# Moving the GpSimd share of the weight splitting and of the RWKV read/tail products onto the Vector engine

A Trainium2 kernel in raw Bass, reviewed for correctness before it was run.

## The reference

~~~python
import math
import jax, jax.numpy as jnp
from jax import lax
import numpy as np
D_MODEL = 1024
BATCH = 1
SEQ = 256
DEPTH = 1
MIX_WIDTH = D_MODEL
HEAD_DIM = 64
RWKV_WIDTH = MIX_WIDTH // 2
RWKV_HEADS = RWKV_WIDTH // HEAD_DIM
MOBA_WIDTH = MIX_WIDTH - RWKV_WIDTH
MOBA_HEADS = MOBA_WIDTH // HEAD_DIM
DECAY_LORA = 64
ICLR_LORA = 64
GATE_LORA = 128
DECAY_SCALE = math.exp(-0.5)
GN_EPS = 64e-5
MOBA_BLOCK = 256
MOBA_TOPK = 3
MOBA_Q_CHUNK = 32
MEM_LEN = 256
XATTN_HEADS = 4
XATTN_HEAD_DIM = D_MODEL // XATTN_HEADS
D_FF = 4 * D_MODEL
NORM_EPS = 1e-6
RWKV_IN = 3 * RWKV_WIDTH + DECAY_LORA + ICLR_LORA + GATE_LORA
MOBA_IN = 3 * MOBA_WIDTH
IN_WIDTH = RWKV_IN + MOBA_IN
kernel_name = "hymba_rwkv7_moba_xattn_sqrelu"
def rms_norm(x, g):
    xf = x.astype(jnp.float32)
    y = xf * lax.rsqrt(jnp.mean(xf * xf, axis=-1, keepdims=True) + NORM_EPS)
    return y * g.astype(jnp.float32)
def rwkv7_time_mix(z, mu, w0, w_up, a0, a_up, g_up, k_k, k_a, r_k, ln_w, ln_b):
    z = z.astype(jnp.float32)
    B, T, _ = z.shape
    H, N = RWKV_HEADS, HEAD_DIM
    z_prev = jnp.pad(z, ((0, 0), (1, 0), (0, 0)))[:, :-1]
    z = z + (z_prev - z) * mu
    r, k, v, wd, ad, gd = jnp.split(
        z, [RWKV_WIDTH, 2 * RWKV_WIDTH, 3 * RWKV_WIDTH,
            3 * RWKV_WIDTH + DECAY_LORA, 3 * RWKV_WIDTH + DECAY_LORA + ICLR_LORA], axis=-1)
    decay = jnp.exp(-DECAY_SCALE * jax.nn.sigmoid(w0 + jnp.tanh(wd) @ w_up))
    a = jax.nn.sigmoid(a0 + ad @ a_up)
    g = jax.nn.sigmoid(gd) @ g_up
    kk = k * k_k
    k = k * (1.0 + (a - 1.0) * k_a)
    hd = lambda t: t.reshape(B, T, H, N)
    r, k, v, decay, a, kk = hd(r), hd(k), hd(v), hd(decay), hd(a), hd(kk)
    kk = kk / jnp.maximum(jnp.sqrt(jnp.sum(kk * kk, axis=-1, keepdims=True)), 1e-12)
    def step(S, inp):
        r_t, w_t, k_t, v_t, kk_t, a_t = inp
        sa = jnp.einsum('bhvk,bhk->bhv', S, -kk_t)
        S = (S * w_t[:, :, None, :] + sa[..., None] * (kk_t * a_t)[:, :, None, :]
             + v_t[..., None] * k_t[:, :, None, :])
        y = jnp.einsum('bhvk,bhk->bhv', S, r_t)
        return S, y
    tm = lambda t: jnp.swapaxes(t, 0, 1)
    S0 = jnp.zeros((B, H, N, N), jnp.float32)
    _, ys = lax.scan(step, S0, (tm(r), tm(decay), tm(k), tm(v), tm(kk), tm(a)))
    y = tm(ys)
    m = jnp.mean(y, axis=-1, keepdims=True)
    var = jnp.mean((y - m) ** 2, axis=-1, keepdims=True)
    y = ((y - m) * lax.rsqrt(var + GN_EPS)).reshape(B, T, RWKV_WIDTH) * ln_w + ln_b
    bonus = jnp.sum(r * k * r_k, axis=-1, keepdims=True) * v
    return (y + bonus.reshape(B, T, RWKV_WIDTH)) * g
def moba_attention(q, k, v):
    B, T, _ = q.shape
    H, D, BLK, QC = MOBA_HEADS, HEAD_DIM, MOBA_BLOCK, MOBA_Q_CHUNK
    Tp = ((T + BLK - 1) // BLK) * BLK
    nb = Tp // BLK
    nc = Tp // QC
    pad = lambda t: jnp.pad(t, ((0, 0), (0, Tp - T), (0, 0))).reshape(B, Tp, H, D).transpose(0, 2, 1, 3)
    q, k, v = pad(q), pad(k), pad(v)
    kb = k.reshape(B, H, nb, BLK, D)
    vb = v.reshape(B, H, nb, BLK, D)
    kmean = jnp.mean(kb.astype(jnp.float32), axis=3)
    gate = jnp.einsum('bhtd,bhnd->bhtn', q.astype(jnp.float32), kmean)
    own = jnp.arange(Tp) // BLK
    past = jnp.arange(nb)[None, :] < own[:, None]
    gate = jnp.where(past, gate, -jnp.inf)
    n_sel = min(MOBA_TOPK, nb)
    _, idx = lax.top_k(gate, n_sel)
    valid = idx < own[None, None, :, None]
    scale = HEAD_DIM ** -0.5
    chunk = lambda t: jnp.moveaxis(t.reshape(B, H, nc, QC, *t.shape[3:]), 2, 0)
    gather = jax.vmap(jax.vmap(lambda t, i: t[i]))
    def attend(args):
        c, q_c, idx_c, val_c = args
        q0 = c * QC
        ob = q0 // BLK
        k_own = lax.dynamic_index_in_dim(kb, ob, axis=2, keepdims=False)
        v_own = lax.dynamic_index_in_dim(vb, ob, axis=2, keepdims=False)
        k_sel = gather(kb, idx_c)
        v_sel = gather(vb, idx_c)
        s_sel = jnp.einsum('bhqd,bhqnkd->bhqnk', q_c, k_sel).astype(jnp.float32) * scale
        s_sel = jnp.where(val_c[..., None], s_sel, -jnp.inf).reshape(B, H, QC, n_sel * BLK)
        s_own = jnp.einsum('bhqd,bhkd->bhqk', q_c, k_own).astype(jnp.float32) * scale
        qpos = q0 + jnp.arange(QC)
        kpos = ob * BLK + jnp.arange(BLK)
        s_own = jnp.where(kpos[None, :] <= qpos[:, None], s_own, -jnp.inf)
        p = jax.nn.softmax(jnp.concatenate([s_sel, s_own], axis=-1), axis=-1)
        p_sel = p[..., :n_sel * BLK].reshape(B, H, QC, n_sel, BLK)
        p_own = p[..., n_sel * BLK:]
        return (jnp.einsum('bhqnk,bhqnkd->bhqd', p_sel, v_sel.astype(jnp.float32))
                + jnp.einsum('bhqk,bhkd->bhqd', p_own, v_own.astype(jnp.float32)))
    outs = lax.map(attend, (jnp.arange(nc), chunk(q), chunk(idx), chunk(valid)))
    out = jnp.moveaxis(outs, 0, 2).reshape(B, H, Tp, D)[:, :, :T]
    return out.transpose(0, 2, 1, 3).reshape(B, T, MOBA_WIDTH)
def memory_cross_attention(u, m, w_q, w_kv, w_o):
    B, T, _ = u.shape
    q = (u @ w_q).reshape(B, T, XATTN_HEADS, XATTN_HEAD_DIM)
    k, v = jnp.split(m @ w_kv, 2, axis=-1)
    k = k.reshape(B, MEM_LEN, XATTN_HEADS, XATTN_HEAD_DIM)
    v = v.reshape(B, MEM_LEN, XATTN_HEADS, XATTN_HEAD_DIM)
    s = jnp.einsum('bthd,bmhd->bhtm', q, k).astype(jnp.float32) * (XATTN_HEAD_DIM ** -0.5)
    p = jax.nn.softmax(s, axis=-1)
    o = jnp.einsum('bhtm,bmhd->bthd', p, v.astype(jnp.float32)).reshape(B, T, D_MODEL)
    return o @ w_o
def setup_inputs(seed: int = 0) -> dict:
    key = jax.random.key(seed)
    ks = jax.random.split(key, 26)
    L = DEPTH
    f32 = jnp.float32
    nrm = lambda k, shape, s: jax.random.normal(k, shape, f32) * s
    return {
        "x": nrm(ks[0], (BATCH, SEQ, D_MODEL), 1.0),
        "mem": nrm(ks[1], (BATCH, MEM_LEN, D_MODEL), 1.0),
        "norm_mix": 1.0 + nrm(ks[2], (L, D_MODEL), 0.02),
        "w_in": nrm(ks[3], (L, D_MODEL, IN_WIDTH), D_MODEL ** -0.5),
        "rwkv_mu": jax.random.uniform(ks[4], (L, RWKV_IN), f32),
        "rwkv_w0": jax.random.uniform(ks[5], (L, RWKV_WIDTH), f32, -3.0, 1.0),
        "rwkv_w_up": nrm(ks[6], (L, DECAY_LORA, RWKV_WIDTH), 0.1 * DECAY_LORA ** -0.5),
        "rwkv_a0": nrm(ks[7], (L, RWKV_WIDTH), 0.1),
        "rwkv_a_up": nrm(ks[8], (L, ICLR_LORA, RWKV_WIDTH), 0.1 * ICLR_LORA ** -0.5),
        "rwkv_g_up": nrm(ks[9], (L, GATE_LORA, RWKV_WIDTH), GATE_LORA ** -0.5),
        "rwkv_k_k": 0.85 + nrm(ks[10], (L, RWKV_WIDTH), 0.02),
        "rwkv_k_a": 1.0 + nrm(ks[11], (L, RWKV_WIDTH), 0.02),
        "rwkv_r_k": nrm(ks[12], (L, RWKV_HEADS, HEAD_DIM), 0.1),
        "rwkv_ln_w": 1.0 + nrm(ks[13], (L, RWKV_WIDTH), 0.02),
        "rwkv_ln_b": nrm(ks[14], (L, RWKV_WIDTH), 0.01),
        "w_mix_out": nrm(ks[15], (L, MIX_WIDTH, D_MODEL), MIX_WIDTH ** -0.5),
        "norm_xattn": 1.0 + nrm(ks[16], (L, D_MODEL), 0.02),
        "norm_mem": 1.0 + nrm(ks[17], (L, D_MODEL), 0.02),
        "w_xq": nrm(ks[18], (L, D_MODEL, D_MODEL), D_MODEL ** -0.5),
        "w_xkv": nrm(ks[19], (L, D_MODEL, 2 * D_MODEL), D_MODEL ** -0.5),
        "w_xo": nrm(ks[20], (L, D_MODEL, D_MODEL), D_MODEL ** -0.5),
        "norm_ffn": 1.0 + nrm(ks[21], (L, D_MODEL), 0.02),
        "w_ff1": nrm(ks[22], (L, D_MODEL, D_FF), D_MODEL ** -0.5),
        "w_ff2": nrm(ks[23], (L, D_FF, D_MODEL), D_FF ** -0.5),
        "norm_final": 1.0 + nrm(ks[24], (D_MODEL,), 0.02),
    }
def reference(x, mem, norm_mix, w_in, rwkv_mu, rwkv_w0, rwkv_w_up, rwkv_a0, rwkv_a_up,
              rwkv_g_up, rwkv_k_k, rwkv_k_a, rwkv_r_k, rwkv_ln_w, rwkv_ln_b, w_mix_out,
              norm_xattn, norm_mem, w_xq, w_xkv, w_xo, norm_ffn, w_ff1, w_ff2, norm_final):
    h = x.astype(jnp.float32)
    for l in range(DEPTH):
        u = rms_norm(h, norm_mix[l])
        z = u @ w_in[l]
        y_rwkv = rwkv7_time_mix(z[..., :RWKV_IN], rwkv_mu[l], rwkv_w0[l], rwkv_w_up[l],
                                rwkv_a0[l], rwkv_a_up[l], rwkv_g_up[l], rwkv_k_k[l],
                                rwkv_k_a[l], rwkv_r_k[l], rwkv_ln_w[l], rwkv_ln_b[l])
        q, k, v = jnp.split(z[..., RWKV_IN:], 3, axis=-1)
        y_moba = moba_attention(q, k, v)
        h = h + jnp.concatenate([y_rwkv, y_moba], axis=-1) @ w_mix_out[l]
        h = h + memory_cross_attention(rms_norm(h, norm_xattn[l]), rms_norm(mem, norm_mem[l]),
                                       w_xq[l], w_xkv[l], w_xo[l])
        a = jnp.square(jax.nn.relu(rms_norm(h, norm_ffn[l]) @ w_ff1[l]))
        h = h + a @ w_ff2[l]
    return rms_norm(h, norm_final).astype(x.dtype)
_drawn_inputs = setup_inputs
def setup_inputs(seed=0):
    import zlib
    import numpy as np
    out = dict(_drawn_inputs(seed))
    spreads = {}
    factors = {'norm_mix': 3.729,
     'rwkv_w_up': 8.0,
     'rwkv_a0': 3.055,
     'rwkv_a_up': 3.557,
     'rwkv_k_k': 200.0,
     'rwkv_k_a': 6.699,
     'rwkv_ln_w': 49.143,
     'rwkv_ln_b': 172.425,
     'norm_xattn': 8.0,
     'norm_mem': 8.0,
     'norm_ffn': 16.98,
     'norm_final': 23.547}
    for name, (base, spread) in spreads.items():
        noise = np.random.default_rng([zlib.crc32(name.encode()), seed]).standard_normal(out[name].shape)
        drawn = base * np.exp(spread * noise) if base else spread * noise
        out[name] = __import__('jax').numpy.asarray(drawn.astype(out[name].dtype))
    for name, factor in factors.items():
        out[name] = (out[name] * factor).astype(out[name].dtype)
    return out
~~~

## The kernel before

This version passed the check below.

Parts that the change does not touch are left out, as marked.

~~~python
import math
from contextlib import ExitStack
import concourse.bass as bass
from concourse import mybir
D, T, M = 1024, 256, 256
KT = D // 128
RW, NH, HD = 512, 8, 64
NP = RW // 128
CH, BLK = 32, 16
NCH = T // CH
NG = 4
DECAY = math.exp(-0.5)
GN_EPS, NORM_EPS = 64e-5, 1e-6
XH, XD = 4, 256
NF = 8
NT = T // 128
NRAW, NSPLIT = 3, 3
NEG = -1e30
PARAMS = [("norm_mix", 8), ("norm_mem", 8), ("norm_xattn", 8), ("norm_ffn", 8), ("norm_final", 8),
          ("rwkv_mu", 14), ("rwkv_w0", 4), ("rwkv_a0", 4), ("rwkv_k_k", 4), ("rwkv_k_a", 4),
          ("rwkv_r_k", 4), ("rwkv_ln_w", 4), ("rwkv_ln_b", 4)]
ROW = {}
for _n, _c in PARAMS:
    ROW[_n] = sum(c for _, c in ROW.values()), _c
NROW = sum(c for _, c in PARAMS)
# ... lines 26 to 42 left out
UNITS = units()
OUTS = []
# ... lines 45 to 47 left out
OUT_OF_HALF = {_s: _o for _o, _x in enumerate(OUTS) for _s in range(_x[1], _x[2] + 1)}
FIRST = {_x[3]: _o for _o, _x in reversed(list(enumerate(OUTS)))}
KIND = {_x[3]: [_o for _o, _y in enumerate(OUTS) if _y[3] == _x[3]] for _x in OUTS}
LAST = {_x[3]: _o for _o, _x in enumerate(OUTS)}
QUARTERS = []
# ... lines 53 to 56 left out
                     ((0, 0), (2, 0), (0, 1), (1, 0), (1, 1), (2, 1), (3, 0), (3, 1))]
    elif UNITS[_u][0] in ("mv", "xv"):
        QUARTERS += [(2 * _u + _i, _p) for _p in range(2) for _i in range(2)]
    elif _u == len(UNITS) - 1:
        QUARTERS += [(2 * _u + _i, _p) for _p in range(2) for _i in range(2)]
    elif UNITS[_u][4] != 1 or _late is None:
        QUARTERS += [(2 * _u + _i, _p) for _i in range(2) for _p in range(2)]
BEGUN, DONE = {}, {}
for _q, (_s, _) in enumerate(QUARTERS):
    BEGUN.setdefault(_s, _q)
    DONE[_s] = _q
ENDS = {DONE[_x[2]]: _o for _o, _x in enumerate(OUTS)}
AFTER = {_q + 1: _o for _q, _o in ENDS.items()}
def nth(o):
    return sum(x[3] == OUTS[o][3] for x in OUTS[:o])
POOL_SPLITS = [*range(3, 12, 2), *range(21, 2 * OUTS[FIRST["mix"]][0], 2)]
def rests(s):
    pool = sum(x <= s for x in POOL_SPLITS)
    return s + 1 - pool, pool
FILL_START = 3
FILL_EARLY = 3, 2, 1, 1, 4, 1, 1, 0, 0, 1, 0, 2, 1, 2, 3, 3, 3, 2
FILL_GROUP = ((1, 1, 0, 1, 1, 1, 0, 1, 1, 1),
              (2, 1, 1, 1, 1, 1, 2, 1, 1, 1),
              (0, 0, 0, 1, 1, 1, 0, 0, 0, 0),
              (3, 0, 0, 1, 0, 1, 1, 0, 0, 1))
FILL_PHI = 1, 1
FILL_STATE = 0, 1, 2, 1, 1, 2, 1
FILL_END = 2, 1, 1, 0, 0
FILL_MIX = 1, 0, 1, 0
FILL_CROSS = (1, 3, 0, 1), (2, 1, 1, 1), (1, 2, 1, 1), (0, 1, 1, 1), (1, 1, 0, 0)
def in_order(do):
    step = [0]
    def moba():
        i, part = divmod(step[0], 3)
# ... lines 91 to 166 left out
PHASE = {_x[3]: 2 * (_x[2] + 1) for _x in OUTS}
# ... lines 168 to 194 left out
def build(nc, io, out):
    f32, f32r = mybir.dt.float32, mybir.dt.float32r
    ALU, ACT, AX = mybir.AluOpType, mybir.ActivationFunctionType, mybir.AxisListType
    ctx = ExitStack()
    with ctx:
        def sb(name, shape, dt=f32):
            return ctx.enter_context(nc.sbuf_tensor(name, shape, dt))
        def sem(name):
            return ctx.enter_context(nc.semaphore(name))
# ... lines 204 to 228 left out
        AR = sb("AR", [128, NP, NT, 2, 128])
        btok = sb("btok", [128, NT, RW])
        U = sb("U", [128, 2 * NH, 128])
        X = sb("X", [128, 4, 512])
# ... lines 233 to 252 left out
        PHI = flat(X[:, :, :])[:, 0:6 * 256].rearrange("p (c h k) -> p c h k", c=6, h=NP)
# ... lines 254 to 257 left out
        gate_up = AR[:, 0, :, :, :].rearrange("p n a t -> p (n a t)")
        xqT = zT[:, 0:8, :]
        sq_out = neu[:, :, :, :].rearrange("p a b c -> p (a b c)")[:, 0:D]
        diagonal = [x.rearrange("p (n c) -> p n c", n=NT) for x in (prob[:, 1, :], probT[:, 0, :])]
        square, square_sum = s1[:, 0:2, :], s2[:, 0:2, :]
        h_tok, ostage = xval, by_token(xkey[:, :, :])
        gain_out, hid_sq = flat(s0[:, :, :]), flat(s3[:, :, :]).rearrange("p (n c) -> p n c", n=2)
        fin = sb("fin", [128, 10])
        r_sq, sq_sum, first_sum, root = fin[:, 0:2], fin[:, 2:6], fin[:, 6:8], fin[:, 8:10]
        bank = [ctx.enter_context(nc.psum_tensor(f"bank{i}", [128, 512], f32)) for i in range(8)]
        B, dense_bank = bank[0:6], bank[6:8]
        out_acc = [[bank[2 * n + j] for j in range(2)] for n in range(NT)]
        raw_in = [sem(f"raw_in{i}") for i in range(NRAW)]
        x_in, mem_in, mix_in = [sem("x_in0"), sem("x_in1")], sem("mem_in"), sem("mix_in")
        act_sums, act_root, dve_diag, pe_spread_rms = sem("act_sums"), sem("act_root"), sem("dve_diag"), sem("pe_spread_rms")
        dve_copy, act_rest, act_factor, pool_tails, pool_R = sem("dve_copy"), sem("act_rest"), sem("act_factor"), sem("pool_tails"), sem("pool_R")
        params_in, lora_in, gate_in, out_done = sem("params_in"), sem("lora_in"), sem("gate_in"), sem("out_done")
        hi_done, lo_done, pool_lo, dense_mm, out_taken = sem("hi_done"), sem("lo_done"), sem("pool_lo"), sem("dense_mm"), sem("out_taken")
        pool_const, pool_link, act_link, dve_link = sem("pool_const"), sem("pool_link"), sem("act_link"), sem("dve_link")
        pe_params, dve_params = sem("pe_params"), sem("dve_params")
        pe_load, act_op, dve_op = sem("pe_load"), sem("act_op"), sem("dve_op")
        pe_square, pool_square = sem("pe_square"), sem("pool_square")
        act_rms, dve_rms = sem("act_rms"), sem("dve_rms")
        act_hidden, dve_hidden = sem("act_hidden"), sem("dve_hidden")
        dve_shift, act_gates, pe_lora, act_lora = sem("dve_shift"), sem("act_gates"), sem("pe_lora"), sem("act_lora")
        dve_sums, act_exp = sem("dve_sums"), sem("act_exp")
        act_kk, pe_kk, dve_kk, act_kkroot, dve_kkinv = sem("act_kk"), sem("pe_kk"), sem("dve_kk"), sem("act_kkroot"), sem("dve_kkinv")
        pe_spread, dve_kk_all, dve_A, dve_B = sem("pe_spread"), sem("dve_kk_all"), sem("dve_A"), sem("dve_B")
        dve_keys, dve_reads = sem("dve_keys"), sem("dve_reads")
        pe_bonus, dve_bonus = sem("pe_bonus"), sem("dve_bonus")
        pe_btok, act_btok, dve_ktok, pe_vtok, act_vtok = sem("pe_btok"), sem("act_btok"), sem("dve_ktok"), sem("pe_vtok"), sem("act_vtok")
        pe_mats, dve_mats, pe_nmat, dve_nmat = sem("pe_mats"), sem("dve_mats"), sem("pe_nmat"), sem("dve_nmat")
        pe_pow2, act_pow2, dve_pow2 = sem("pe_pow2"), sem("act_pow2"), sem("dve_pow2")
# ... lines 291 to 322 left out
        def tokens_of(n):
            return slice(128 * n, 128 * n + 128)
        def split_views(s):
            u, i = divmod(s, 2)
            k = 8
# ... lines 328 to 338 left out
            return {"x": 0, "mem": 4, "mix": 8, "xo": 12}[what] + j
        def load_bank(m, q):
            return B[q] if m == 0 else B[4 + q % 2]
        block = ctx.enter_context(nc.Block())
        @block.sync
        def _(sp):
            sp.dma_start(prow[0:8, :], io["norm_mix"].rearrange("l (r p) -> (l r) p", p=128)).then_inc(mix_in, 16)
            x = io["x"].rearrange("b (n p) d -> p (b n) d", p=128)
            for half in range(2):
                c = slice(512 * half, 512 * half + 512)
                sp.dma_start(stage[0][:, :, c], x[:, :, c]).then_inc(x_in[half], 16)
            def load_unit(u):
                what, src, r, c, _ = UNITS[u]
                if u >= NRAW:
                    sp.wait_ge(hi_done, 2 * (u - NRAW) + 2)
                    by_dve, by_pool = rests(2 * (u - NRAW) + 1)
                    sp.wait_ge(lo_done, by_dve)
                    if by_pool:
                        sp.wait_ge(pool_lo, by_pool)
                w = io[src].rearrange("l (k p) n -> p (l k) n", p=128)
                k, n = (4, 512) if what == "f2" else (8, 256)
                sp.dma_start(raw[:, u % NRAW, :].rearrange("p (k c) -> p k c", k=k),
                             w[:, r:r + k, c:c + n]).then_inc(raw_in[u % NRAW], 16)
            load_unit(0)
            for name, (r, c) in ROW.items():
                if name != "norm_mix":
                    v = io[name]
                    v = v.rearrange("l h d -> (l h d)") if len(v.shape) == 3 else \
                        v.rearrange("l d -> (l d)") if len(v.shape) == 2 else v
                    sp.dma_start(prow[r:r + c, :], v.rearrange("(r p) -> r p", p=128)).then_inc(params_in, 16)
            sp.dma_start(lora_up[0:64, :], io["rwkv_w_up"].rearrange("l r c -> (l r) c")).then_inc(lora_in, 16)
            sp.dma_start(lora_up[64:128, :], io["rwkv_a_up"].rearrange("l r c -> (l r) c")).then_inc(lora_in, 16)
            sp.dma_start(stage[1], io["mem"].rearrange("b (n p) d -> p (b n) d", p=128)).then_inc(mem_in, 16)
            for u in range(1, len(UNITS)):
                load_unit(u)
                if u == len(UNITS) - 8:
                    sp.wait_ge(dve_gate, 4)
                    sp.dma_start(gain_out, io["norm_final"].unsqueeze(0).to_broadcast([128, D])).then_inc(gain_in, 16)
            o = out.rearrange("b (n p) d -> p (b n) d", p=128)
            for n in range(NT):
                for j, done in enumerate((act_final, dve_final)):
                    c = slice(512 * j, 512 * j + 512)
                    sp.wait_ge(done, n + 1)
                    sp.dma_start(o[:, n, c], ostage[:, n, c]).then_inc(out_done, 16)
            sp.wait_ge(out_done, 64)
        @block.gpsimd
        def _(pool):
            n = [0]
            def link(ins):
                n[0] += 1
                ins.then_inc(pool_link, 1)
                pool.wait_ge(pool_link, n[0])
            def select(ap, pattern, base, cm, op=ALU.is_ge, fill=0.0):
                link(nc.gpsimd.affine_select(out=ap, in_=ap, compare_op=op, fill=fill, base=base,
# ... lines 393 to 395 left out
            nc.gpsimd.memset(eps[:, 0:1], NORM_EPS)
            nc.gpsimd.memset(ones[:, :], 1.0 / D).then_inc(pool_const, 1)
            for t, v in ((hblock, 1.0 / HD), (maskX, 1.0), (mask_d, 1.0), (mask_n, 1.0), (ind, 1.0), (indT, 1.0),
                         (causal, 0.0)):
# ... lines 400 to 407 left out
            select(ind[:, :, :], [[-128, NP], [HD, 8]], HD - 1, -1)
            it = indT[:, :, :].rearrange("j n (b k) -> j n b k", b=2)
            select(it, [[-2, NP], [-1, 2], [0, HD]], 0, 1, ALU.is_equal)
            for part in range(4):
                m = maskX[:, part, :]
                select(m, [[1, 128]], 0 if part % 2 else -1, -1)
                select(m.rearrange("p (c r) -> p c r", r=CH), [[-CH, 128 // CH], [0, CH]], 0, 1)
            for m, sign in ((mask_d, -1), (mask_n, 1)):
                select(m[:, :], [[-sign, 128]], -1, sign)
                mb = m[:, :].rearrange("p (c r) -> p c r", r=BLK)
                select(mb, [[-BLK, 128 // BLK], [0, BLK]], 0, 1)
                select(mb, [[BLK, 128 // BLK], [0, BLK]], BLK - 1, -1)
            link(nc.gpsimd.tensor_tensor(maskX[:, 0, :], maskX[:, 0, :], mask_d[:, :], ALU.subtract))
            nc.gpsimd.affine_select(out=causal[:, :, :], in_=causal[:, :, :], compare_op=ALU.is_ge, fill=NEG, base=0,
                                    pattern=[[128, NT], [-1, 256]], channel_multiplier=1).then_inc(pool_const, 1)
            def split_lo(s):
                pool.wait_ge(hi_done, s + 1)
                r, view = split_views(s)
                nc.gpsimd.tensor_tensor(view(w_lo), r, view(w_hi).bitcast(f32), ALU.subtract).then_inc(pool_lo, 1)
            for s in POOL_SPLITS[:5]:
                split_lo(s)
            pool.wait_ge(dve_A, 1)
            pool.wait_ge(dve_shift, 5)
            nc.gpsimd.tensor_tensor(AR[:, :, :, 1, :].rearrange("p a n t -> p (a n) t"),
                                    zT[:, 0:4, :].rearrange("p a (n t) -> p (a n) t", n=NT),
                                    s2[:, :, :].rearrange("p a (n t) -> p (a n) t", n=NT), ALU.mult).then_inc(pool_R, 1)
            pool.wait_ge(dve_keys, 1)
            at_end = pend[:, :, :].rearrange("p a c -> p (a c)").unsqueeze(2).to_broadcast([128, NP * NCH, CH])
            nc.gpsimd.tensor_tensor(s0[:, :, :].rearrange("p a (c t) -> p (a c) t", t=CH),
                                    s3[:, :, :].rearrange("p a (c t) -> p (a c) t", t=CH), at_end, ALU.mult)
            nc.gpsimd.tensor_tensor(s1[:, :, :].rearrange("p a (c t) -> p (a c) t", t=CH),
                                    s4[:, :, :].rearrange("p a (c t) -> p (a c) t", t=CH), at_end, ALU.mult)\
                .then_inc(pool_tails, 1)
            for s in POOL_SPLITS[5:]:
                split_lo(s)
            pool.wait_ge(dve_q, NG)
            pool.dma_start(gate_up, io["rwkv_g_up"].rearrange("l r c -> (l r) c")).then_inc(gate_in, 16)
            for count, what in enumerate(("mix", "xo")):
                for j in range(4):
                    pool.wait_ge(out_taken, FIRST[what] + j + 1)
                    if j == 0 and count:
                        pool.wait_ge(pe_square, 1)
                    h = hT[:, 2 * j:2 * j + 2, :]
                    if j == 0:
                        link(nc.gpsimd.tensor_tensor(square_sum, h, h, ALU.mult))
                        continue
                    link(nc.gpsimd.tensor_tensor(square, h, h, ALU.mult))
                    last = nc.gpsimd.tensor_tensor(square_sum, square_sum, square, ALU.add)
                    if j < 3:
                        link(last)
                last.then_inc(pool_square, 1)
        @block.tensor
        def _(pe):
            mm, turn_op = nc.tensor.matmul, nc.tensor.transpose
            pe.wait_ge(pool_const, 1)
            at = [0]
            def quarter(q):
                s, part = QUARTERS[q]
                what, _, r, _, _ = UNITS[s // 2]
                if q == BEGUN[s]:
                    o = OUT_OF_HALF.get(s, 0)
                    if what != "f2" and s == OUTS[o][1] and o >= 2:
                        pe.wait_ge(out_taken, o - 1)
                    pe.wait_ge(hi_done, s + 1)
                    by_dve, by_pool = rests(s)
                    if s in POOL_SPLITS:
                        pe.wait_ge(pool_lo, by_pool)
                    else:
                        pe.wait_ge(lo_done, by_dve)
                _, view = split_views(s)
                wh, wl = view(w_hi), view(w_lo)
                if what == "f2":
                    down(q, s, part, wh, wl)
                    return
                o = OUT_OF_HALF[s]
                which = 1 if what in ("xk", "xv", "xo") else 0
                opening = o - FIRST[what] <= (what in ("xo", "f1")) and s == OUTS[o][1]
                if what == "mix" and q == BEGUN[s] and s == OUTS[FIRST[what]][1]:
                    pe.wait_ge(dve_values, NH)
                b = dense_bank[o % 2]
                if what in ("mv", "xv"):
                    dst = b[:, 256 * part:256 * part + 256]
                    for k in range(4):
                        xk = 4 * (s % 2) + k
# ... lines 492 to 495 left out
                    if q == DONE[s]:
                        last.then_inc(dense_mm, 1)
                    return
                dst = b[:, (s % 2) * T:(s % 2) * T + T]
                for k in range(4 * part, 4 * part + 4):
# ... lines 501 to 505 left out
                    if opening and what in ("z", "xk", "xq", "f1") and k % 2 == 0:
                        pe.wait_ge(dve_op, op_no({"z": "x", "xk": "mem", "xq": "mix", "f1": "xo"}[what], k // 2) + 1)
                    mm(dst, wh[:, k, :], op_hi[which][:, k, :], start=first, stop=False)
                    mm(dst, wh[:, k, :], op_lo[which][:, k, :], start=False, stop=False)
                    last = mm(dst, wl[:, k, :], op_hi[which][:, k, :], start=False, stop=final)
                if q == DONE[s]:
                    last.then_inc(dense_mm, 1)
            def down(q, s, n, wh, wl):
                _, _, r, _, j = UNITS[s // 2]
# ... lines 515 to 527 left out
                elif q == DONE[s]:
                    last.then_inc(dense_mm, 1)
            def dense(n):
                for q in range(at[0], at[0] + n):
# ... lines 532 to 534 left out
            def residual(i):
                n, j = divmod(i, 2)
                if i == 0:
                    pe.wait_ge(out_taken, LAST["xo"] + 1)
                    pe.wait_ge(dve_rms, 4)
                if i >= 2:
# ... lines 541 to 544 left out
            def params(part):
# ... lines 546 to 548 left out
                else:
                    pe.wait_ge(params_in, 16 * (len(PARAMS) - 1))
                    pe.wait_ge(dve_params, 1)
                    turn_op(B[4][:, 0:NROW], prow[0:NROW, :], ident[0:NROW, 0:NROW]).then_inc(pe_params, 1)
# ... lines 553 to 605 left out
            def by_pair(banks, lhs, rhs, signal):
                for p in range(NP):
                    last = mm(B[banks[p // 2]][:, (p % 2) * T:(p % 2) * T + T], lhs(p), rhs(p), start=True, stop=True)
                last.then_inc(signal, 1)
            def key_sums():
                pe.wait_ge(pool_const, 2)
                pe.wait_ge(act_kk, 1)
                pe.wait_ge(act_lora, 1)
                head_sums(s4, pe_kk)
            def keys(step):
                if step:
                    return
                pe.wait_ge(dve_kkinv, 1)
                by_pair((1, 2), lambda p: indT[:, p, :], lambda p: hsum[:, :], pe_spread)
            def tokens():
                pe.wait_ge(pool_tails, 1)
                pe.wait_ge(dve_kk_all, 1)
                for src, b in ((s0, 0), (s1, 2)):
                    for n in range(NT):
                        for p in range(NP):
                            last = turn_op(B[b + n][:, tokens_of(p)], src[:, p, tokens_of(n)], ident[:, :])
                last.then_inc(pe_btok, 1)
            def bonus():
                pe.wait_ge(dve_shift, 7)
                pe.wait_ge(act_btok, 1)
                pe.wait_ge(dve_ktok, 1)
                for n in range(NT):
                    for p in range(NP):
                        last = turn_op(B[1 + n][:, tokens_of(p)], zT[:, 8 + p, tokens_of(n)], ident[:, :])
                last.then_inc(pe_vtok, 1)
                pe.wait_ge(dve_reads, 1)
# ... lines 637 to 746 left out
            def states_out():
                pe.wait_ge(dve_state, NCH - 2)
                for h in range(NH):
                    for c in range(1, NCH):
# ... lines 751 to 766 left out
            def scores(who, h):
                if who == "x":
                    pe.wait_ge(out_taken, FIRST["xq"] + h + 1)
                elif h == 0:
                    pe.wait_ge(out_taken, FIRST["mq"] + 4)
                no = head_no(who, h)
                if no:
# ... lines 774 to 822 left out
        def _(act):
# ... lines 824 to 875 left out
            def take(o):
                n = nth(o)
                act.wait_ge(dense_mm, OUTS[o][2] + 1)
                if n >= 2:
                    act.wait_ge(dve_hidden, n - 1)
                op(tmp[:, n % 2, :], dense_bank[o % 2][:, :], ACT.Relu).then_inc(out_taken, 1)
            def load(m, q):
                n = 4 * m + q
                if m == 0:
                    act.wait_ge(dve_copy, q + 1)
                    if q == 0:
                        act.wait_ge(dve_params, 1)
# ... lines 888 to 911 left out
            def rms(i):
# ... lines 913 to 915 left out
                act.wait_ge(pe_square, i - 1)
                act.wait_ge(out_taken, FIRST["mix"] + 4)
                op(rinv[:, 0, :], B[5][:, 0:T], ACT.Sqrt, bias=eps[:, 0:1]).then_inc(act_rms, 1)
            def gates():
                act.wait_ge(dve_shift, 1)
                op(zT[:, 13, :], zT[:, 13, :], ACT.Sigmoid)
                op(zT[0:64, 12, :], zT[0:64, 12, :], ACT.Tanh).then_inc(act_gates, 1)
            def rates():
                act.wait_ge(pe_lora, 1)
# ... lines 925 to 929 left out
            def decays():
                act.wait_ge(dve_sums, 1)
                op(s2[:, :, :], s1[:, :, :], ACT.Exp, scale=-DECAY)
                op(s0[:, :, :], s0[:, :, :], ACT.Exp, scale=-DECAY)
                op(s1[:, :, :], s1[:, :, :], ACT.Exp, scale=DECAY).then_inc(act_exp, 1)
            def key_sums():
                act.wait_ge(dve_shift, 3)
                for p in range(NP):
                    last = op(s4[:, p, :], zT[:, 4 + p, :], ACT.Square, scale=gain("rwkv_k_k", p))
# ... lines 939 to 942 left out
            def keys(step):
                if step == 2:
                    act.wait_ge(dve_A, 1)
                    for p in range(NP):
                        last = op(s0[:, p, :], s3[:, p, :], ACT.Identity, scale=gain("rwkv_k_a", p), bias=one_k_a[:, p:p + 1])
                    last.then_inc(act_factor, 1)
            def tokens():
                act.wait_ge(pe_btok, 1)
# ... lines 951 to 976 left out
            def outq(g):
                act.wait_ge(pe_outq, g + 1)
                n, p = g // 2, 2 * (g % 2)
                op(s0[:, p:p + 2, tokens_of(n)], pair(B[2][:, 0:256]), ACT.Copy).then_inc(act_out, 1)
            def phi(half):
                if half == 0:
# ... lines 983 to 989 left out
            def deviation():
                act.wait_ge(dve_center, 1)
                op(s1[:, :, :], s0[:, :, :], ACT.Square).then_inc(act_dev, 1)
                act.wait_ge(pe_var, 1)
                op(hsum[:, :], B[0][0:8, 0:T], ACT.Sqrt, scale=1.0 / HD, bias=eps[0:8, 1:2]).then_inc(act_std, 1)
            def gate():
                for b in range(2):
                    act.wait_ge(dve_gate, b + 1)
                    op(op_hi[0][:, 2 * b:2 * b + 2, :], s0[:, 2 * b:2 * b + 2, :], ACT.Copy).then_inc(act_gate, 1)
            def scores(who, h):
                act.wait_ge(dve_scores, head_no(who, h) + 1)
# ... lines 1001 to 1042 left out
        @block.vector
        def _(dve):
            tt, ts, stt, cp = (nc.vector.tensor_tensor, nc.vector.tensor_scalar,
                               nc.vector.scalar_tensor_tensor, nc.vector.tensor_copy)
            dve.wait_ge(pool_const, 1)
            at, links = [0], [0]
            def link(ins):
                links[0] += 1
                ins.then_inc(dve_link, 1)
                dve.wait_ge(dve_link, links[0])
            def split_lo(s):
                dve.wait_ge(hi_done, s + 1)
                r, view = split_views(s)
                tt(view(w_lo), r, view(w_hi).bitcast(f32), ALU.subtract).then_inc(lo_done, 1)
            def quarter(q):
                if q % 2 == 0 and q // 2 + 2 < 2 * len(UNITS) and q // 2 + 2 not in POOL_SPLITS:
                    split_lo(q // 2 + 2)
                if q in AFTER and q not in ENDS:
                    follow(AFTER[q])
                if q in ENDS:
                    if OUTS[ENDS[q]][3] != "f1":
                        take(ENDS[q], *OUTS[ENDS[q]][3:5])
            def follow(o):
                what, j = OUTS[o][3:5]
                if what == "z":
                    shift(nth(o), j)
                if what == "xo":
                    operand(what, j)
                if what == "f1":
                    hidden(nth(o))
            def dense(n):
# ... lines 1074 to 1076 left out
            def take(o, what, j):
                dve.wait_ge(dense_mm, OUTS[o][2] + 1)
                src = pair(dense_bank[o % 2][:, :])
                if what in ("mix", "xo"):
                    h = hT[:, 2 * j:2 * j + 2, :]
                    if what == "xo":
                        dve.wait_ge(pool_square, 1)
                    dve.wait_ge(out_taken, o)
                    tt(h, src, h, ALU.add).then_inc(out_taken, 1)
                    return
                n = nth(o)
                if what == "z" and n:
                    dve.wait_ge(dve_shift, n)
                if what in ("mv", "xv"):
                    values_of, m = (mval, 0) if what == "mv" else (xval, 1)
                    for n in range(NT):
                        last = ts(values_of[:, n, 256 * j:256 * j + 256], dense_bank[o % 2][:, 256 * n:256 * n + 256],
                                  row_sum[:, 2 * m + n:2 * m + n + 1], None, ALU.mult)
                    last.then_inc(out_taken, 1)
                    return
                if what in ("z", "xk", "xv"):
# ... lines 1098 to 1103 left out
                r = 1 if what in ("xk", "xv") else 0
                tt(dst, src, rinv[:, r:r + 1, :].to_broadcast([128, 2, T]), ALU.mult).then_inc(out_taken, 1)
            def shift(n, j):
                dve.wait_ge(act_rest, n + 1)
                for a in range(2):
                    t = 2 * j + a
                    last = stt(out=zT[:, t, 1:T], in0=tmp[:, 0, a * T:a * T + T - 1], scalar=gain("rwkv_mu", t),
                               in1=zT[:, t, 1:T], op0=ALU.mult, op1=ALU.add)
                last.then_inc(dve_shift, 1)
            def operand(what, j):
                dve.wait_ge(act_op, op_no(what, j) + 1)
# ... lines 1115 to 1120 left out
            def hidden(n):
                dve.wait_ge(out_taken, FIRST["f1"] + n + 1)
                sq = hid_sq[:, n % 2, :]
                link(tt(sq, tmp[:, n % 2, :], tmp[:, n % 2, :], ALU.mult))
                dve.wait_ge(act_hidden, n + 1)
                k = 4 * (n // 2 % 2) + 2 * (n % 2)
                tt(op_lo[1][:, k:k + 2, :], pair(sq), op_hi[1][:, k:k + 2, :].bitcast(f32),
                   ALU.subtract).then_inc(dve_hidden, 1)
            def params(part):
                dve.wait_ge(pe_params, part + 1)
# ... lines 1131 to 1139 left out
            def load(m, q):
                if m == 0:
                    for c in ((0, 1), (2,), (3,), ())[q]:
                        dve.wait_ge(pe_load, c + 1)
                        cp(hT[:, 2 * c:2 * c + 2, :], pair(B[c][:, :])).then_inc(dve_copy, 1)
                    dve.wait_ge(dve_copy, q + 1)
                    dve.wait_ge(dve_params, 1)
                elif q == 0:
# ... lines 1148 to 1175 left out
            def sums():
                dve.wait_ge(act_lora, 1)
                dve.wait_ge(pool_const, 2)
                link(nc.vector.tensor_tensor_scan(out=flat(s1[:, :, :]), data0=reset, data1=flat(s0[:, :, :]),
                                                  initial=0.0, op0=ALU.mult, op1=ALU.add))
                tt(s0[:, :, :], s1[:, :, :], s0[:, :, :], ALU.subtract).then_inc(dve_sums, 1)
            def key_norm():
                dve.wait_ge(pe_kk, 1)
# ... lines 1184 to 1186 left out
            def keys(step):
# ... lines 1188 to 1195 left out
                if step == 1:
                    dve.wait_ge(dve_kk_all, 1)
                    dve.wait_ge(act_exp, 1)
                    cp(pend[:, :, :], s2[:, :, CH - 1::CH])
                    stt(out=AR[:, :, :, 0, :].rearrange("p a n t -> p (a n) t"), in0=q(s4), scalar=-1.0,
                        in1=q(s0), op0=ALU.mult, op1=ALU.mult).then_inc(dve_A, 1)
                if step == 2:
                    dve.wait_ge(act_factor, 1)
                    link(tt(rate, kk, rate, ALU.mult))
                    tt(rate, rate, p_inv, ALU.mult).then_inc(dve_B, 1)
                if step == 3:
                    dve.wait_ge(dve_B, 1)
                    link(tt(kz, flat(s0[:, :, :]), kz, ALU.mult))
                    tt(kk, kz, p_inv, ALU.mult).then_inc(dve_keys, 1)
            def reads():
                dve.wait_ge(dve_shift, 5)
                dve.wait_ge(pool_R, 1)
                for p in range(NP):
                    last = stt(out=s2[:, p, :], in0=zT[:, p, :], scalar=gain("rwkv_r_k", p), in1=zT[:, 4 + p, :],
                               op0=ALU.mult, op1=ALU.mult)
                last.then_inc(dve_reads, 1)
            def bonus():
                dve.wait_ge(pe_bonus, 1)
                for a, b in ((0, 3), (2, 0)):
                    last = stt(out=s2[:, a:a + 2, :], in0=pair(B[b][:, :]), scalar=float(HD), in1=zT[:, 8 + a:10 + a, :],
                               op0=ALU.mult, op1=ALU.mult)
                last.then_inc(dve_bonus, 1)
            def tokens():
                dve.wait_ge(pe_btok, 1)
                dve.wait_ge(dve_reads, 1)
                cp(ktok[:, 0, :], B[2][:, :])
                cp(ktok[:, 1, :], B[3][:, :]).then_inc(dve_ktok, 1)
# ... lines 1228 to 1245 left out
            def pow4(g):
                dve.wait_ge(pe_pow4, g + 1)
                tt(neu[:, 4, :, :], quad(B[2][:, :]), neu[:, 4, :, :], ALU.add).then_inc(dve_pow4, 1)
            def pow8(g):
                dve.wait_ge(pe_pow8, g + 1)
                tt(neu[:, 4, :, :], quad(B[0][:, :]), neu[:, 4, :, :], ALU.add).then_inc(dve_pow8, 1)
            def sides(g):
                dve.wait_ge(pe_sides, g + 1)
                tt(neu[:, 4, :, :], quad(B[1][:, :]), neu[:, 4, :, :], ALU.add).then_inc(dve_inverse, 1)
            def solved(g):
                dve.wait_ge(pe_solved, g + 1)
                tt(U[:, 4 * g:4 * g + 4, :], quad(B[1][:, :]), neu[:, 0, :, :], ALU.add).then_inc(dve_solved, 1)
            def outq(g):
                dve.wait_ge(pe_outq, g + 1)
                n, p = g // 2, 2 * (g % 2)
                tt(s1[:, p:p + 2, tokens_of(n)], pair(B[3][:, 0:256]), AR[:, p:p + 2, n, 1, :], ALU.add).then_inc(dve_q, 1)
            def phi(half):
                if half == 0:
                    for p in range(NP):
                        ts(s2[:, p, :], s2[:, p, :], gain("rwkv_ln_b", p), None, ALU.add).then_inc(dve_ln_b, 1)
            def from_bank(b):
                return B[b][:, 0:256].rearrange("p (h v) -> p h v", h=NP)
            def psi(c):
# ... lines 1269 to 1276 left out
                else:
                    tt(s4[:, :, 0:HD], from_bank(3 - c % 2), s4[:, :, 0:HD], ALU.add).then_inc(dve_psi, 1)
            def state(c):
                dve.wait_ge(dve_psi, c + 1)
                dve.wait_ge(pe_state, c)
                tt(states[:, c, :, :], from_bank(c % 2), s4[:, :, 0:HD], ALU.add).then_inc(dve_state, 1)
            def states_out():
                dve.wait_ge(pe_states_out, 1)
# ... lines 1285 to 1298 left out
            def normalize():
# ... lines 1300 to 1304 left out
                link(last)
                tt(s0[:, :, :], s0[:, :, :], s2[:, :, :], ALU.add).then_inc(dve_norm, 1)
            def gate():
                dve.wait_ge(dve_norm, 1)
                dve.wait_ge(pe_gate, 1)
                for b in range(2):
                    y = s0[:, 2 * b:2 * b + 2, :]
                    tt(y, pair(B[(0, 3)[b]][:, :]), y, ALU.mult).then_inc(dve_gate, 1)
                for b in range(2):
                    dve.wait_ge(act_gate, b + 1)
                    tt(op_lo[0][:, 2 * b:2 * b + 2, :], s0[:, 2 * b:2 * b + 2, :],
                       op_hi[0][:, 2 * b:2 * b + 2, :].bitcast(f32), ALU.subtract).then_inc(dve_gate, 1)
            def scores(who, h):
                no = head_no(who, h)
# ... lines 1319 to 1340 left out
            def values(who, h):
                dve.wait_ge(act_values, head_no(who, h) + 1)
                if who == "m":
                    r, k = rows(h), 4 + h // 2
                    tt(op_lo[0][r, k, :], B[4][r, 0:T], op_hi[0][r, k, :].bitcast(f32), ALU.subtract).then_inc(dve_values, 1)
                else:
                    k = slice(2 * h, 2 * h + 2)
                    tt(op_lo[1][:, k, :], pair(B[4][:, :]), op_hi[1][:, k, :].bitcast(f32), ALU.subtract)\
                        .then_inc(dve_values, 1)
            def finish():
# ... lines 1351 to 1353 left out
                for i, (n, j) in enumerate(((0, 0), (1, 0), (0, 1), (1, 1))):
# ... lines 1355 to 1359 left out
                    dve.wait_ge(dve_h, i + 1)
                    tt(ostage[:, n, c], h, gain_out[:, c], ALU.mult).then_inc(dve_hgain, 1)
                    if j == 0:
                        dve.wait_ge(act_hsum, i + 1)
# ... lines 1364 to 1376 left out
INPUTS = ["x", "mem", "norm_mix", "w_in", "rwkv_mu", "rwkv_w0", "rwkv_w_up", "rwkv_a0", "rwkv_a_up", "rwkv_g_up",
          "rwkv_k_k", "rwkv_k_a", "rwkv_r_k", "rwkv_ln_w", "rwkv_ln_b", "w_mix_out", "norm_xattn", "norm_mem",
          "w_xq", "w_xkv", "w_xo", "norm_ffn", "w_ff1", "w_ff2", "norm_final"]
def kernel(**inputs):
# ... lines 1381 to 1385 left out
    for name in INPUTS:
        a = np.ascontiguousarray(inputs[name])
        arrays[f"in_{name}"] = a
        io[name] = nc.dram_tensor(f"in_{name}", a.shape, mybir.dt.from_np(a.dtype), kind="ExternalInput").ap()
    out = nc.dram_tensor("out", (1, T, D), mybir.dt.float32, kind="ExternalOutput").ap()
# ... lines 1391 to 1393 left out
~~~

## The change

The version gives the Vector engine every low-part weight split, where GpSimd used to take some odd halves, so that one counter `lo_done` numbers all halves and `POOL_SPLITS`, `rests` and `pool_lo` go away. It also moves the decayed read vectors (the second row of `AR`) and the two chunk-end products (`s0`, `s1`) from GpSimd into the Vector engine's `reads()`, with `dve_tails` signalling TensorE. GpSimd keeps the constants, the gate DMA and the squared sums. The arithmetic is meant to stay the same while the cross-engine handshakes become simpler.

~~~diff
--- before.py
+++ after.py
@@ -68,12 +68,8 @@
 ENDS = {DONE[_x[2]]: _o for _o, _x in enumerate(OUTS)}
 AFTER = {_q + 1: _o for _q, _o in ENDS.items()}
 def nth(o):
     return sum(x[3] == OUTS[o][3] for x in OUTS[:o])
-POOL_SPLITS = [*range(3, 12, 2), *range(21, 2 * OUTS[FIRST["mix"]][0], 2)]
-def rests(s):
-    pool = sum(x <= s for x in POOL_SPLITS)
-    return s + 1 - pool, pool
 FILL_START = 3
 FILL_EARLY = 3, 2, 1, 1, 4, 1, 1, 0, 0, 1, 0, 2, 1, 2, 3, 3, 3, 2
 FILL_GROUP = ((1, 1, 0, 1, 1, 1, 0, 1, 1, 1),
               (2, 1, 1, 1, 1, 1, 2, 1, 1, 1),
@@ -269,11 +265,11 @@
         out_acc = [[bank[2 * n + j] for j in range(2)] for n in range(NT)]
         raw_in = [sem(f"raw_in{i}") for i in range(NRAW)]
         x_in, mem_in, mix_in = [sem("x_in0"), sem("x_in1")], sem("mem_in"), sem("mix_in")
         act_sums, act_root, dve_diag, pe_spread_rms = sem("act_sums"), sem("act_root"), sem("dve_diag"), sem("pe_spread_rms")
-        dve_copy, act_rest, act_factor, pool_tails, pool_R = sem("dve_copy"), sem("act_rest"), sem("act_factor"), sem("pool_tails"), sem("pool_R")
+        dve_copy, act_rest, act_factor, dve_tails = sem("dve_copy"), sem("act_rest"), sem("act_factor"), sem("dve_tails")
         params_in, lora_in, gate_in, out_done = sem("params_in"), sem("lora_in"), sem("gate_in"), sem("out_done")
-        hi_done, lo_done, pool_lo, dense_mm, out_taken = sem("hi_done"), sem("lo_done"), sem("pool_lo"), sem("dense_mm"), sem("out_taken")
+        hi_done, lo_done, dense_mm, out_taken = sem("hi_done"), sem("lo_done"), sem("dense_mm"), sem("out_taken")
         pool_const, pool_link, act_link, dve_link = sem("pool_const"), sem("pool_link"), sem("act_link"), sem("dve_link")
         pe_params, dve_params = sem("pe_params"), sem("dve_params")
         pe_load, act_op, dve_op = sem("pe_load"), sem("act_op"), sem("dve_op")
         pe_square, pool_square = sem("pe_square"), sem("pool_square")
@@ -350,12 +346,9 @@
             def load_unit(u):
                 what, src, r, c, _ = UNITS[u]
                 if u >= NRAW:
                     sp.wait_ge(hi_done, 2 * (u - NRAW) + 2)
-                    by_dve, by_pool = rests(2 * (u - NRAW) + 1)
-                    sp.wait_ge(lo_done, by_dve)
-                    if by_pool:
-                        sp.wait_ge(pool_lo, by_pool)
+                    sp.wait_ge(lo_done, 2 * (u - NRAW) + 2)
                 w = io[src].rearrange("l (k p) n -> p (l k) n", p=128)
                 k, n = (4, 512) if what == "f2" else (8, 256)
                 sp.dma_start(raw[:, u % NRAW, :].rearrange("p (k c) -> p k c", k=k),
                              w[:, r:r + k, c:c + n]).then_inc(raw_in[u % NRAW], 16)
@@ -419,28 +412,8 @@
                 select(mb, [[BLK, 128 // BLK], [0, BLK]], BLK - 1, -1)
             link(nc.gpsimd.tensor_tensor(maskX[:, 0, :], maskX[:, 0, :], mask_d[:, :], ALU.subtract))
             nc.gpsimd.affine_select(out=causal[:, :, :], in_=causal[:, :, :], compare_op=ALU.is_ge, fill=NEG, base=0,
                                     pattern=[[128, NT], [-1, 256]], channel_multiplier=1).then_inc(pool_const, 1)
-            def split_lo(s):
-                pool.wait_ge(hi_done, s + 1)
-                r, view = split_views(s)
-                nc.gpsimd.tensor_tensor(view(w_lo), r, view(w_hi).bitcast(f32), ALU.subtract).then_inc(pool_lo, 1)
-            for s in POOL_SPLITS[:5]:
-                split_lo(s)
-            pool.wait_ge(dve_A, 1)
-            pool.wait_ge(dve_shift, 5)
-            nc.gpsimd.tensor_tensor(AR[:, :, :, 1, :].rearrange("p a n t -> p (a n) t"),
-                                    zT[:, 0:4, :].rearrange("p a (n t) -> p (a n) t", n=NT),
-                                    s2[:, :, :].rearrange("p a (n t) -> p (a n) t", n=NT), ALU.mult).then_inc(pool_R, 1)
-            pool.wait_ge(dve_keys, 1)
-            at_end = pend[:, :, :].rearrange("p a c -> p (a c)").unsqueeze(2).to_broadcast([128, NP * NCH, CH])
-            nc.gpsimd.tensor_tensor(s0[:, :, :].rearrange("p a (c t) -> p (a c) t", t=CH),
-                                    s3[:, :, :].rearrange("p a (c t) -> p (a c) t", t=CH), at_end, ALU.mult)
-            nc.gpsimd.tensor_tensor(s1[:, :, :].rearrange("p a (c t) -> p (a c) t", t=CH),
-                                    s4[:, :, :].rearrange("p a (c t) -> p (a c) t", t=CH), at_end, ALU.mult)\
-                .then_inc(pool_tails, 1)
-            for s in POOL_SPLITS[5:]:
-                split_lo(s)
             pool.wait_ge(dve_q, NG)
             pool.dma_start(gate_up, io["rwkv_g_up"].rearrange("l r c -> (l r) c")).then_inc(gate_in, 16)
             for count, what in enumerate(("mix", "xo")):
                 for j in range(4):
@@ -468,13 +441,9 @@
                     o = OUT_OF_HALF.get(s, 0)
                     if what != "f2" and s == OUTS[o][1] and o >= 2:
                         pe.wait_ge(out_taken, o - 1)
                     pe.wait_ge(hi_done, s + 1)
-                    by_dve, by_pool = rests(s)
-                    if s in POOL_SPLITS:
-                        pe.wait_ge(pool_lo, by_pool)
-                    else:
-                        pe.wait_ge(lo_done, by_dve)
+                    pe.wait_ge(lo_done, s + 1)
                 _, view = split_views(s)
                 wh, wl = view(w_hi), view(w_lo)
                 if what == "f2":
                     down(q, s, part, wh, wl)
@@ -617,9 +586,9 @@
                     return
                 pe.wait_ge(dve_kkinv, 1)
                 by_pair((1, 2), lambda p: indT[:, p, :], lambda p: hsum[:, :], pe_spread)
             def tokens():
-                pe.wait_ge(pool_tails, 1)
+                pe.wait_ge(dve_tails, 1)
                 pe.wait_ge(dve_kk_all, 1)
                 for src, b in ((s0, 0), (s1, 2)):
                     for n in range(NT):
                         for p in range(NP):
@@ -1054,9 +1023,9 @@
                 dve.wait_ge(hi_done, s + 1)
                 r, view = split_views(s)
                 tt(view(w_lo), r, view(w_hi).bitcast(f32), ALU.subtract).then_inc(lo_done, 1)
             def quarter(q):
-                if q % 2 == 0 and q // 2 + 2 < 2 * len(UNITS) and q // 2 + 2 not in POOL_SPLITS:
+                if q % 2 == 0 and q // 2 + 2 < 2 * len(UNITS):
                     split_lo(q // 2 + 2)
                 if q in AFTER and q not in ENDS:
                     follow(AFTER[q])
                 if q in ENDS:
@@ -1208,9 +1177,15 @@
                     link(tt(kz, flat(s0[:, :, :]), kz, ALU.mult))
                     tt(kk, kz, p_inv, ALU.mult).then_inc(dve_keys, 1)
             def reads():
                 dve.wait_ge(dve_shift, 5)
-                dve.wait_ge(pool_R, 1)
+                q = lambda x: x.rearrange("p a (n t) -> p (a n) t", n=NT)
+                tt(AR[:, :, :, 1, :].rearrange("p a n t -> p (a n) t"), q(zT[:, 0:4, :]), q(s2[:, :, :]), ALU.mult)
+                dve.wait_ge(dve_keys, 1)
+                at_end = pend[:, :, :].rearrange("p a c -> p (a c)").unsqueeze(2).to_broadcast([128, NP * NCH, CH])
+                chunks = lambda x: x[:, :, :].rearrange("p a (c t) -> p (a c) t", t=CH)
+                tt(chunks(s0), chunks(s3), at_end, ALU.mult)
+                tt(chunks(s1), chunks(s4), at_end, ALU.mult).then_inc(dve_tails, 1)
                 for p in range(NP):
                     last = stt(out=s2[:, p, :], in0=zT[:, p, :], scalar=gain("rwkv_r_k", p), in1=zT[:, 4 + p, :],
                                op0=ALU.mult, op1=ALU.mult)
                 last.then_inc(dve_reads, 1)
~~~

## The check

The check is the build for the chip, then a run in the instruction-level simulator with its race detector on. The run must end, and the outputs must be finite and agree with the reference within bounds. The ways it can end:

A. it passes
B. a data race: two accesses to the same memory (SBUF, PSUM or DRAM) that nothing orders, a PSUM bank conflict among them
C. a semaphore race: a wait that different increments can meet, or an increment or clear that is not ordered with a wait and can change what the wait sees
D. deadlock or hang: instructions wait on each other for ever, whether the build finds the cycle, the simulator stops, or the run times out
E. NaN or inf turns up in an output or on the way
F. wrong values: finite, but they differ from the reference by more than the check allows
G. a read of memory that was never written or still holds another tile's data, or an access out of bounds
H. the build refuses the kernel: no space, an operand or instruction that the hardware rules do not allow, or a check of the builder such as low-precision accumulation
I. the chip stops the program with an error

## The review, before the run

**Split counts.** Before, `POOL_SPLITS` began at 3, so halves 0, 1 and 2 were already on the Vector engine. Half 2 comes from `quarter(0)`, and halves 0 and 1 from code not shown. Now `split_lo(q // 2 + 2)` runs at every even q, so s = 2, 3, 4, ... follow in order with none skipped. After half s, `lo_done` is s+1. TensorE's `pe.wait_ge(lo_done, s + 1)` and SP's `sp.wait_ge(lo_done, 2 * (u - NRAW) + 2)` match that. For u = 3 SP waits for 2, which is halves 0 and 1, the last readers of that raw slot. One engine increments the counter in program order, so no wait can be met by a different increment.

**Deadlock over the splits.** The split of s sits at Vector quarter 2s-4. In the interleaved order `(0,0),(2,0),(0,1),...`, half s0+2 begins at quarter 2·s0+1 and its split is at 2·s0, so the split still comes first. Odd halves 13 to 19, and everything from "mix" on, already used this schedule. The added `hi_done` waits at odd s therefore follow a proven pattern.

**`w_lo`/`w_hi` reuse.** The Vector engine writes `w_lo` after `hi_done`, as it already did for its own halves. TensorE still waits for the low part before using a half.

**R product.** It reads `zT[:, 0:4]` after the kept `dve.wait_ge(dve_shift, 5)`. It reads `s2`, written by ScalarE, after the `act_exp` wait in `keys(1)`. It writes only `AR[..., 1, :]`, disjoint from the A rows. GpSimd's old waits were on `dve_A` and `dve_shift`; the Vector engine has `dve_A` back through ScalarE's `act_factor` and waits on `dve_shift` itself, so it knows at least as much here.

**Tails.** `s3` is finished by `dve_B`, waited on in `keys(3)`. `s4` is finished by `dve_keys`, waited on just before the products. `pend` was written before the instruction that raises `dve_A`, and the path through ScalarE's `act_factor` brings that order back. The last reader of old `s0` is the linked `kz` product, and the last reader of old `s1` (`p_inv`) raises `dve_keys`. Both overwrites are ordered.

**Does `reads()` come after `keys(3)`?** It must. It already consumed the modified key in `zT[:, 4 + p, :]`, which `keys(3)` writes, and the bonus would otherwise have been wrong. So the self-wait on `dve_keys` cannot hang. Vector `tokens()` waits for `dve_reads`, so `reads()` precedes that step in the stream, and TensorE's wait on `dve_tails` in `tokens()` closes no cycle.

**Consumers.** `dve_tails` is raised by the last of three in-order instructions and so covers R, `s0` and `s1`. TensorE also waits for `dve_reads` in `bonus()`. Vector `outq` reads R only after `pe_outq`, which follows that wait. The gate DMA into `AR` still waits for `dve_q`. The later GpSimd squares into `s1`/`s2` wait for `out_taken` of "mix", after the Vector engine's mixing work.

**Least trusted place.** R reads `s2`, and the later `stt(out=s2[:, p, :], ...)` overwrites it with no new semaphore between. The old `pool_R` wait ordered this across engines; now it is write-after-read on one in-order queue, with two other products in between. The Trainium skill's page on the Vector engine warns about same-engine read-after-write, which is a different case. The passing version has a similar shape on ScalarE, though there the overwriting instruction also reads the buffer, in place: `decays()` reads `s1` in its first Exp and overwrites it in its third with no wait. Some self-waits elsewhere (`dve_shift` in `take`) look stricter, so a little risk stays.

**Shapes and rules.** The views are those GpSimd used: 8×128 for R, and 32×32 with a stride-0 last dimension for the tails. All operands start at partition 0, all are SBUF, and the fp32 subtract into `w_lo` already existed on this engine. A leftover use of a removed name in the unshown lines would break the build, but nothing suggests one.

**Numerics.** The same products and subtractions run in fp32. No new unwritten memory is read.

Chances: A 85, B 7, C 1, D 3, E 0.5, F 1, G 0.5, H 1.5, I 0.5.

Forecast: A

## The result

The version failed with a data race.

~~~text
RaceCondition: Single-core race (core 0)
WRITE(s2) without proper synchronization with prior op READ(s2) which is DVE instruction #72, but this WRITE is only synchronized with DVE instructions through #68.
Prior Instruction I-5419 : DVE TensorTensor wait:S[dve_shift]>=5 out=[dt.float32@AR_set+128:[[2048, 128], [256, 8], [1, 128]]] in=[dt.float32@zT_set:[[3584, 128], [1, 1024]], dt.float32@s2_set:[[1024, 128], [1, 1024]]] op=AluOpType.mult 
Current Instruction I-5423 : DVE TensorScalarPtr out=[dt.float32@s2_set:[[1024, 128], [1, 256]]] in=[dt.float32@zT_set:[[3584, 128], [1, 256]], dt.float32@par_set+70:[[82, 128], [1, 1]], dt.float32@zT_set+1024:[[3584, 128], [1, 256]]] op0=AluOpType.mult reverse0=False op1=AluOpType.mult reverse1=False apply_transpose=False is_tensor_scalar_addr=False is_scalar_tensor_tensor=True is_tensor_tensor_scan=False negate_second_output=False 
~~~

## The repair

A later version passed the same check. Against the failing version:

~~~diff
--- before.py
+++ after.py
@@ -260,19 +260,20 @@
         gain_out, hid_sq = flat(s0[:, :, :]), flat(s3[:, :, :]).rearrange("p (n c) -> p n c", n=2)
         fin = sb("fin", [128, 10])
         r_sq, sq_sum, first_sum, root = fin[:, 0:2], fin[:, 2:6], fin[:, 6:8], fin[:, 8:10]
         bank = [ctx.enter_context(nc.psum_tensor(f"bank{i}", [128, 512], f32)) for i in range(8)]
         B, dense_bank = bank[0:6], bank[6:8]
         out_acc = [[bank[2 * n + j] for j in range(2)] for n in range(NT)]
         raw_in = [sem(f"raw_in{i}") for i in range(NRAW)]
         x_in, mem_in, mix_in = [sem("x_in0"), sem("x_in1")], sem("mem_in"), sem("mix_in")
         act_sums, act_root, dve_diag, pe_spread_rms = sem("act_sums"), sem("act_root"), sem("dve_diag"), sem("pe_spread_rms")
-        dve_copy, act_rest, act_factor, dve_tails = sem("dve_copy"), sem("act_rest"), sem("act_factor"), sem("dve_tails")
+        dve_copy, act_rest, act_factor, dve_tails, dve_R = (
+            sem(n) for n in ("dve_copy", "act_rest", "act_factor", "dve_tails", "dve_R"))
         params_in, lora_in, gate_in, out_done = sem("params_in"), sem("lora_in"), sem("gate_in"), sem("out_done")
         hi_done, lo_done, dense_mm, out_taken = sem("hi_done"), sem("lo_done"), sem("dense_mm"), sem("out_taken")
         pool_const, pool_link, act_link, dve_link = sem("pool_const"), sem("pool_link"), sem("act_link"), sem("dve_link")
         pe_params, dve_params = sem("pe_params"), sem("dve_params")
         pe_load, act_op, dve_op = sem("pe_load"), sem("act_op"), sem("dve_op")
         pe_square, pool_square = sem("pe_square"), sem("pool_square")
         act_rms, dve_rms = sem("act_rms"), sem("dve_rms")
         act_hidden, dve_hidden = sem("act_hidden"), sem("dve_hidden")
         dve_shift, act_gates, pe_lora, act_lora = sem("dve_shift"), sem("act_gates"), sem("pe_lora"), sem("act_lora")
@@ -1173,24 +1174,26 @@
                     link(tt(rate, kk, rate, ALU.mult))
                     tt(rate, rate, p_inv, ALU.mult).then_inc(dve_B, 1)
                 if step == 3:
                     dve.wait_ge(dve_B, 1)
                     link(tt(kz, flat(s0[:, :, :]), kz, ALU.mult))
                     tt(kk, kz, p_inv, ALU.mult).then_inc(dve_keys, 1)
             def reads():
                 dve.wait_ge(dve_shift, 5)
                 q = lambda x: x.rearrange("p a (n t) -> p (a n) t", n=NT)
-                tt(AR[:, :, :, 1, :].rearrange("p a n t -> p (a n) t"), q(zT[:, 0:4, :]), q(s2[:, :, :]), ALU.mult)
+                tt(AR[:, :, :, 1, :].rearrange("p a n t -> p (a n) t"), q(zT[:, 0:4, :]), q(s2[:, :, :]), ALU.mult)\
+                    .then_inc(dve_R, 1)
                 dve.wait_ge(dve_keys, 1)
                 at_end = pend[:, :, :].rearrange("p a c -> p (a c)").unsqueeze(2).to_broadcast([128, NP * NCH, CH])
                 chunks = lambda x: x[:, :, :].rearrange("p a (c t) -> p (a c) t", t=CH)
                 tt(chunks(s0), chunks(s3), at_end, ALU.mult)
                 tt(chunks(s1), chunks(s4), at_end, ALU.mult).then_inc(dve_tails, 1)
+                dve.wait_ge(dve_R, 1)
                 for p in range(NP):
                     last = stt(out=s2[:, p, :], in0=zT[:, p, :], scalar=gain("rwkv_r_k", p), in1=zT[:, 4 + p, :],
                                op0=ALU.mult, op1=ALU.mult)
                 last.then_inc(dve_reads, 1)
             def bonus():
                 dve.wait_ge(pe_bonus, 1)
                 for a, b in ((0, 3), (2, 0)):
                     last = stt(out=s2[:, a:a + 2, :], in0=pair(B[b][:, :]), scalar=float(HD), in1=zT[:, 8 + a:10 + a, :],
                                op0=ALU.mult, op1=ALU.mult)
~~~

## Which parts matter

Each of these was run through the same check:

- only the part of the repair at lines 269 to 269 (from `dve_copy, act_rest, act_factor, dve_tails = sem("dve_copy"), sem("act_`) of the failing version: failed with a data race, as before
- the repair without its part at lines 1182 to 1182 (from `tt(AR[:, :, :, 1, :].rearrange("p a n t -> p (a n) t"), q(zT[:, 0:4, :`) of the failing version: deadlocked ("DeadlockException: Deadlock detected! / simulate(): machine quiescent with 36 timeline(s) still parked — deadlock: /   core 0 I-336: parked on SemWait { wait: SyncWait { sync_type: semaphore, id: 187, ant_name: Some("dve_q"), wait_mode: sem_ge_imm, wait_value: Some(4), wait_reg: None }, receive_overhead_ns: 8 }")
- the repair without its part at lines 1188 to 1188 (from `for p in range(NP):`) of the failing version: failed with a data race, as before

## Why

**The fault.** In the failing version `reads()` first forms the R product:

`tt(AR[:, :, :, 1, :].rearrange("p a n t -> p (a n) t"), q(zT[:, 0:4, :]), q(s2[:, :, :]), ALU.mult)`

It reads all of `s2`, and it carries no increment. Further down in the same function the loop `stt(out=s2[:, p, :], ...)` overwrites `s2`. Both run on the Vector engine.

The only wait between them is `dve.wait_ge(dve_keys, 1)`. The increment of `dve_keys` hangs on the last product of `keys(3)`, which comes earlier in the Vector stream than the R product. Passing that wait therefore says nothing about whether the R product has finished. The two tail products lie in between, but `reads()` does not wait for either.

**How the message comes about.** The prior instruction I-5419 is the R product: its output is `AR_set+128` and its inputs are `zT_set` and `s2_set`. The current instruction I-5423 writes `s2_set` at offset 0 and reads `zT_set+1024`. With 256 tokens per row, 1024 is row 4, so this is the trip p = 0 of the loop.

The checker numbers the R product as Vector instruction #72 and finds the write ordered only through #68. That agrees with a last wait whose increment lies before the R product. The instruction behind #68 is not named in the message.

**Why the version before passed.** The R product ran on GpSimd and raised `pool_R`, and `reads()` waited with `dve.wait_ge(pool_R, 1)` before its `stt` loop. That wait also protected `s2` against the overwrite. When the product moved, the wait was deleted and nothing took over this duty.

**The repair.** It has three parts:

- It declares `dve_R`.
- It adds `.then_inc(dve_R, 1)` to the R product.
- It places `dve.wait_ge(dve_R, 1)` in front of the `stt` loop.

The wait does the ordering, and the increment gives it something to wait for. The runs show this:

- The declaration alone fails with the race as before.
- Without the wait the race remains, even though the increment is there.
- Without the increment the simulator deadlocks. In code order, the Vector engine stops at `dve.wait_ge(dve_R, 1)` in `reads()`, and no instruction raises `dve_R`. The additions in `outq`, which raise `dve_q`, lie behind that point: they depend on TensorE work that needs the tokens and `dve_reads`. The printed parked wait on `dve_q` at 4 matches GpSimd's `pool.wait_ge(dve_q, NG)`, so it is a consequence. The remaining 35 parked entries are not printed.

The repair is an actual ordering: the overwrite cannot start before the R product has signalled completion. It does not merely quiet the check.

**What has nothing to do with it.** The repair leaves alone the renumbering of `lo_done`, the removal of `POOL_SPLITS` and `rests`, the tail products and `dve_tails`, and the repaired version passes.

**What stays open.** Waiting on `dve_tails` before the loop, or wrapping the R product in `link(...)`, might serve as well. Neither was run.

## On a chip

No harm on a chip is shown. The Trainium skill's page "VectorE: DVE Perf Modes" measures a same-engine stale-data hazard for a read after a write and found it gone with one intervening Vector operation. The page "TensorE: Matmul & The Clock Gate" gives VectorE's queue as strict FIFO. Here a write follows a read with two other products in between. Neither page reports a measurement of this case, so only the checker's objection is established.

## The review in hindsight

The review found the exact pair of accesses and named it the least trusted place, then gave B only 7. The step that went wrong is "now it is write-after-read on one in-order queue, with two other products in between." It took queue order as enough for the race detector without establishing that.

Its support was that `decays()` "reads `s1` in its first Exp and overwrites it in its third with no wait". But that third Exp itself reads `s1` and overwrites it in place, while the `stt` loop writes `s2` without reading it, so the two do not have the same shape.

The printed Vector code gave a hint the other way. `link()` makes the engine wait on its own increment. In `sums()` a linked scan reads `s0` just before the next instruction overwrites it, though that link is also needed because the next instruction reads the `s1` that the scan wrote. The review also held `s0` and `s1` to a stricter standard, crediting the linked `kz` product and the `dve_keys` wait with "Both overwrites are ordered." By that standard `s2` fails, as no wait covers the R product: `dve_keys` is raised before it.

The accounting of splits, `lo_done` and `dve_tails` was right; the repair leaves them unchanged and passes.

## What to carry to other kernels

When work moves from one engine to another and a cross-engine wait is deleted, list every hazard that wait covered, the overwriting of an operand included, and name what now orders each. In this run the race detector did not take program order on the Vector queue as ordering a read before a later write of the same buffer. Check also that the increment behind a remaining wait is raised by the access it is meant to protect, or by something ordered after that access has completed. Add the increment and the wait together: here the increment alone left the race, and the wait alone deadlocked.
